# A change to a kernel

A Trainium2 kernel in raw Bass. Each change is traced through the code before it is run; then its result is given, and at the end why.

## The inputs

From the reference program:

~~~python
D_MODEL = 1024
BATCH = 1
SEQ = 1024
DEPTH = 1
CHUNK = 64
HEAD_DIM = 64
NORM_EPS = 1e-6
SB_HEADS = 4
SB_BLOCK = 128
SWA_HEADS = 4
SWA_KV_HEADS = 2
SWA_GROUP = SWA_HEADS // SWA_KV_HEADS
SWA_WINDOW = 128
SWA_WINDOW_CHUNKS = SWA_WINDOW // CHUNK
GLA_HEADS = 4
GLA_DK = 64
GLA_DV = 128
GLA_GATE_RANK = 16
GLA_GATE_TAU = 16.0
SB_W = SB_HEADS * HEAD_DIM
SWA_QW = SWA_HEADS * HEAD_DIM
SWA_KVW = SWA_KV_HEADS * HEAD_DIM
GLA_KW = GLA_HEADS * GLA_DK
GLA_VW = GLA_HEADS * GLA_DV
MIX_W = SB_W + SWA_QW + GLA_VW
IN_SPLITS = (SB_W, SB_W, SB_W, SWA_QW, SWA_KVW, SWA_KVW, GLA_KW, GLA_KW, GLA_VW, GLA_VW, GLA_GATE_RANK)
IN_W = sum(IN_SPLITS)
PEER_HEADS = 8
PEER_KEYS = 128
PEER_EXPERTS = PEER_KEYS * PEER_KEYS
PEER_DQ = 256
PEER_TOPK = 16
PEER_TOKEN_BLOCK = 128
kernel_name = "hybrid_sb_swa_gla_peer_trunk"
F32 = jnp.float32
_drawn_inputs = setup_inputs
def setup_inputs(seed: int = 0) -> dict:
    key = jax.random.key(seed)
    ks = jax.random.split(key, 20)
    n = jax.random.normal
    L, D = DEPTH, D_MODEL
    return {
        "x": n(ks[0], (BATCH, SEQ, D), F32),
        "c": n(ks[1], (BATCH, D), F32),
        "w_ada": n(ks[2], (L, D, 6 * D), F32) * (0.3 * D ** -0.5),
        "b_ada": n(ks[3], (L, 6 * D), F32) * 0.01,
        "g_norm_mix": 1.0 + 0.02 * n(ks[4], (L, D), F32),
        "w_in": n(ks[5], (L, D, IN_W), F32) * D ** -0.5,
        "g_q": 1.0 + 0.02 * n(ks[6], (L, HEAD_DIM), F32),
        "g_k": 1.0 + 0.02 * n(ks[7], (L, HEAD_DIM), F32),
        "sinks": 0.5 * n(ks[8], (L, SWA_HEADS), F32),
        "w_gla_a": n(ks[9], (L, GLA_GATE_RANK, GLA_KW), F32) * GLA_GATE_RANK ** -0.5,
        "b_gla_a": 0.01 * n(ks[10], (L, GLA_KW), F32),
        "g_mix_out": 1.0 + 0.02 * n(ks[11], (L, MIX_W), F32),
        "w_out": n(ks[12], (L, MIX_W, D), F32) * MIX_W ** -0.5,
        "g_norm_ffn": 1.0 + 0.02 * n(ks[13], (L, D), F32),
        "w_peer_q": n(ks[14], (L, D, PEER_HEADS * PEER_DQ), F32) * D ** -0.5,
        "peer_keys": n(ks[15], (L, 2, PEER_KEYS, PEER_DQ // 2), F32) * (PEER_DQ // 2) ** -0.5,
        "peer_u": n(ks[16], (L, PEER_EXPERTS, D), F32) * D ** -0.5,
        "peer_v": n(ks[17], (L, PEER_EXPERTS, D), F32),
    }
def setup_inputs(seed=0):
    import zlib
    import numpy as np
    out = dict(_drawn_inputs(seed))
    spreads = {}
    factors = {'b_ada': 3.414,
     'g_norm_mix': 6.988,
     'g_q': 8.0,
     'g_k': 8.0,
     'sinks': 8.0,
     'w_gla_a': 3.623,
     'b_gla_a': 64.0,
     'g_mix_out': 21.594,
     'g_norm_ffn': 26.198}
    for name, (base, spread) in spreads.items():
        noise = np.random.default_rng([zlib.crc32(name.encode()), seed]).standard_normal(out[name].shape)
        drawn = base * np.exp(spread * noise) if base else spread * noise
        out[name] = __import__('jax').numpy.asarray(drawn.astype(out[name].dtype))
    for name, factor in factors.items():
        out[name] = (out[name] * factor).astype(out[name].dtype)
    return out
~~~

## The kernel

This version passes the check below. Parts that the changes do not touch are left out, as marked.

~~~python
from contextlib import ExitStack
import numpy as np
import concourse.bass as bass
from concourse import mybir
F32 = mybir.dt.float32
F32R = mybir.dt.float32r
U32 = mybir.dt.uint32
ALU = mybir.AluOpType
ACT = mybir.ActivationFunctionType
AX = mybir.AxisListType
P = 128
T = 1024
NT = T // P
D = 1024
KD = D // P
HALF = 512
EPS = 1e-6
HD = 64
H = 4
DV = 128
CHUNK = 64
# ... lines 22 to 24 left out
KEYS = 128
TOPK = 16
# ... lines 27 to 31 left out
TM_SBV, TM_SWQ, TM_SWK, TM_SWV, TM_GV, TM_GG = 0, 256, 512, 640, 768, 1280
QKG = 6
SWA_ORDER = (0, 2, 1, 3)
NA = 4
NB_TILES = NT - NA
TA = NA * P
TBD = NB_TILES * P
PICKS = P * NA
class Steps:
    def __init__(self, eng, sem):
        self.eng, self.sem, self.n = eng, sem, 0
# ... lines 43 to 56 left out
def allocators(nc, ctx):
    def sb(name, shape, dt=F32):
        return ctx.enter_context(nc.sbuf_tensor(name, shape, dt))
    def ps(name, shape, dt=F32):
        return ctx.enter_context(nc.psum_tensor(name, shape, dt))
    def sem(name):
        TAKEN.append(nc.alloc_semaphore(name))
        return TAKEN[-1]
    return sb, ps, sem
class Norm:
    def __init__(self, nc, ctx, k, src, which, hi, lo, tag):
        sb, ps, sem = allocators(nc, ctx)
        self.nc, self.k, self.src, self.which, self.hi, self.lo = nc, k, src, which, hi, lo
        self.x = sb(tag + "x", [P, 4, D])
        self.square = sb(tag + "square", [P, D])
        self.ssq = sb(tag + "ssq", [P, NT])
        self.std = sb(tag + "std", [P, NT])
        self.rstd = sb(tag + "rstd", [P, NT])
        self.eps = sb(tag + "eps", [P, 1])
        self.xn = sb(tag + "xn", [P, 2, D])
        self.full = sb(tag + "full", [P, 2, KD, P])
        self.turned = ps(tag + "turned", [P, 2, KD, P])
        self.x_in = [sem(tag + f"x_in{b}") for b in range(4)]
        (self.ssq_ready, self.std_ready, self.rstd_ready, self.normed, self.turned_ready, self.full_ready,
         self.hi_ready, self.lo_ready, self.eps_ready) = map(
            sem, [tag + n for n in ("ssq_ready", "std_ready", "rstd_ready", "normed", "turned_ready", "full_ready",
                                    "hi_ready", "lo_ready", "eps_ready")])
    def columns(self, parts, n):
        per = NT // len(parts)
        return parts[n // per][:, :, n % per * P:(n % per + 1) * P]
# ... lines 87 to 99 left out
    def split_high(self, act, n):
        act.wait_ge(self.full_ready, n + 1)
        self.nc.scalar.activation(self.columns(self.hi, n), self.full[:, n % 2], ACT.Copy).then_inc(self.hi_ready, 1)
# ... lines 103 to 122 left out
    def split_low(self, pool, n):
        pool.wait_ge(self.hi_ready, n + 1)
        self.nc.gpsimd.tensor_tensor(self.columns(self.lo, n), self.full[:, n % 2],
                                     self.columns(self.hi, n).bitcast(F32), ALU.subtract).then_inc(self.lo_ready, 1)
# ... lines 127 to 176 left out
        sb, ps, sem = allocators(nc, ctx)
# ... lines 178 to 290 left out
        sb, ps, sem = allocators(nc, ctx)
# ... lines 292 to 374 left out
def stick_breaking(nc, k, d, fm, tm, o, w_out):
    units = [(h, j) for h in range(H) for j in range(NT - 1, -1, -1)]
    REST = slice(H * HD, D)
    SQRT_AT = NT + 1
    SCALE_AT = SQRT_AT + 3
    assert SCALE_AT + 2 * NT <= len(units)
    DEPTH = 3
# ... lines 382 to 385 left out
        sb, ps, sem = allocators(nc, ctx)
        soft = sb("sb_soft", [P, DEPTH, T])
        sp_sb = sb("sb_p", [P, 2, T])
        run = sb("sb_run", [P, 2, T])
# ... lines 390 to 595 left out
        sb, ps, sem = allocators(nc, ctx)
# ... lines 597 to 736 left out
        sb, ps, sem = allocators(nc, ctx)
# ... lines 738 to 931 left out
    def __init__(self, d, raw, arrived):
        self.d, self.raw, self.arrived = d, raw, arrived
# ... lines 934 to 936 left out
def project_out(nc, k, d, o, w_out, x1):
    with ExitStack() as ctx:
        sb, ps, sem = allocators(nc, ctx)
        full = sb("po_full", [P, 2, KD, P])
        hi = sb("po_hi", [P, KD, T], F32R)
        lo = sb("po_lo", [P, KD, T], F32R)
# ... lines 943 to 950 left out
        stored = [sem("po_stored0"), sem("po_stored1")]
# ... lines 952 to 957 left out
        with nc.Block() as block:
# ... lines 959 to 975 left out
            def _(act):
                def split_w(s):
                    act.wait_ge(w_in, 16 * (s + 1))
                    nc.scalar.activation(whi[:, s], raw[:], ACT.Copy).then_inc(whi_ready, 1)
                split_w(0)
                for n in range(NT):
# ... lines 982 to 986 left out
                    nc.scalar.activation(full[:, n % 2], turned[:, n % 2], ACT.Copy).then_inc(full_ready, 1)
                    act.wait_ge(full_ready, n + 1)
                    nc.scalar.activation(hi[:, :, n * P:(n + 1) * P], full[:, n % 2], ACT.Copy).then_inc(hi_ready, 1)
            @block.vector
            def _(dve):
# ... lines 992 to 994 left out
                def residual(n):
                    s, t = units[n]
                    dve.wait_ge(y_ready, n + 1)
                    nc.vector.tensor_tensor(gated[:, n % 2], y[:, n % 2], k.gate1[:, s * HALF:(s + 1) * HALF],
                                            ALU.mult).then_inc(gated_ready, 1)
# ... lines 1000 to 1003 left out
                for n in range(NT):
                    dve.wait_ge(hi_ready, n + 1)
                    at = slice(n * P, (n + 1) * P)
# ... lines 1007 to 1016 left out
            def _(pe):
                def turn(n):
# ... lines 1019 to 1025 left out
                for n, (s, t) in enumerate(units):
# ... lines 1027 to 1032 left out
                    for kk in range(KD):
                        for a, b in ((hi, whi), (hi, wlo), (lo, whi)):
                            mm = nc.tensor.matmul(y[:, n % 2], a[:, kk, t * P:(t + 1) * P], b[:, s, kk],
                                                  start=kk == 0 and a is hi and b is whi, stop=kk == KD - 1 and a is lo)
                    mm.then_inc(y_ready, 1)
# ... lines 1038 to 1064 stand in the diff
        self.load(sp, 1, 1)
    def load_and_store(self, sp, n, c, more):
        if more:
# ... lines 1068 to 1079 stand in the diff
            act.wait_ge(self.dots_ready, n - 1)
        self.nc.scalar.activation(self.uhi[:, c], self.u[:, c], ACT.Copy).then_inc(self.uhi_ready, 1)
    def split_low(self, eng, n, c, first):
        eng.wait_ge(self.uhi_ready, n + 1)
        if not first:
            eng.wait_ge(self.dots_ready, n - 1)
        eng.tensor_tensor(self.ulo[:, c], self.u[:, c], self.uhi[:, c].bitcast(F32),
                          ALU.subtract).then_inc(self.ulo_ready, 1)
    def dots(self, pe, n, c, first):
# ... lines 1089 to 1108 stand in the diff
        self.d = d
        self.raw, self.keys, self.iota = sb("ro_raw", [P, 2, KD, P]), sb("ro_keys", [P, 2, KEYS]), sb("ro_iota", [P, TOPK])
        self.w_in, self.const_in = sem("ro_w_in"), sem("ro_const_in")
    def load(self, sp):
        sp.dma_start(self.raw[:], self.d["w_peer_q"][0]).then_inc(self.w_in, 16)
        sp.dma_start(self.keys[:], self.d["peer_keys_T"]).then_inc(self.const_in, 16)
        sp.dma_start(self.iota[:], self.d["iota_rep"][:, 0:TOPK]).then_inc(self.const_in, 16)
def route(nc, k, d, hi, lo, first_T, second_T, gate_T, sparse, acts, inputs):
    ROWS = 3
    SHORT = 4
    WIDE = ROWS * TOPK
    CAND = WIDE + (TOPK - ROWS) * SHORT
    assert all((a + 1) * (b + 1) > TOPK for a in range(ROWS, TOPK) for b in range(SHORT, TOPK))
    LOWEST = -3.0e38
# ... lines 1123 to 1129 stand in the diff
        wlo = sb("ro_wlo", [P, 2, KD, P], F32R)
        qT = sb("ro_qT", [P, 2, T])
        score = sb("ro_score", [P, 2, NT, KEYS])
        rest = sb("ro_rest", [P, NT, KEYS])
# ... lines 1134 to 1144 left out
        pick = sb("ro_pick", [P, NT, TOPK, TOPK])
# ... lines 1146 to 1150 left out
        hi_ready, lo_ready, q_ready, qT_ready, s_ready, score_ready, score_used, shifted_ready, \
            exp_ready, vec = map(sem, ("ro_hi_ready", "ro_lo_ready", "ro_q_ready", "ro_qT_ready",
# ... lines 1153 to 1155 left out
        token_ready, expert_ready = sem("ro_token_ready"), sem("ro_expert_ready")
        LINKS = 26
        with nc.Block() as block:
            @block.sync
            def _(sp):
                ahead.load_first(sp)
                def chunks(h):
                    for c in range(PER_HEAD):
                        ahead.load_and_store(sp, PER_HEAD * h + c, c % 2, True)
# ... lines 1165 to 1167 left out
                with sp.Fori(1, PH - 1) as h:
                    sp.wait_ge(lo_ready, 2 * h + 2)
                    sp.dma_start(raw[:], d["w_peer_q"][bass.ds(h + 1, 1)].rearrange("a p b k c -> (a p) b k c")).then_inc(w_in, 16)
                    chunks(h)
                chunks(PH - 1)
                for n in range(PH * PER_HEAD, ROUTED):
                    ahead.load_and_store(sp, n, n % 2, n < ROUTED - 2)
                ahead.stores_done(sp, ROUTED)
            @block.gpsimd
            def _(pool):
                def split(h, p):
                    pool.wait_ge(hi_ready, 2 * h + p + 1)
                    nc.gpsimd.tensor_tensor(wlo[:, p], raw[:, p], whi[:, p].bitcast(F32),
                                            ALU.subtract).then_inc(lo_ready, 1)
                def head(h, last):
                    for c in range(PER_HEAD):
# ... lines 1184 to 1190 stand in the diff
                with pool.Fori(1, PH - 1) as h:
                    head(h, False)
                head(PH - 1, True)
                for n in range(PH * PER_HEAD, ROUTED):
                    ahead.split_low(pool, n, n % 2, False)
            @block.tensor
            def _(pe):
                pe.wait_ge(const_in, 32)
                def queries(h, p, first):
# ... lines 1200 to 1202 left out
                    for s in range(2):
                        at = slice(s * HALF, (s + 1) * HALF)
# ... lines 1205 to 1218 left out
                def dots(h, pair, first):
                    for c in range(2):
                        ahead.dots(pe, PER_HEAD * h + 2 * pair + c, c, first and pair == 0)
# ... lines 1222 to 1238 left out
                for n, src in enumerate((first_key, second_key, gate)):
                    dst = (q_ps[:], s_ps[:].rearrange("p t c -> p (t c)"), q_ps[:])[n]
# ... lines 1241 to 1248 left out
            def _(act):
                def split(h, p):
                    act.wait_ge(w_in, 16 * h + 16)
                    nc.scalar.activation(whi[:, p], raw[:, p], ACT.Copy).then_inc(hi_ready, 1)
                def head(h, first, last):
# ... lines 1254 to 1263 left out
                    def chunks(pair):
                        for c in range(2):
                            n, turn = PER_HEAD * h + 2 * pair + c, PER_HEAD // 2 * h + pair
                            ahead.gelu(act, n, c, turn, first and pair == 0)
                            ahead.split_high(act, n + 2, c, turn + 1, False)
# ... lines 1269 to 1303 left out
            def _(dve):
                def gates(h, count, signal=None):
# ... lines 1306 to 1313 left out
                def head(h, first):
                    base = 0 if first else h * LINKS - 3
                    done = [0]
                    def link(ins):
                        done[0] += 1
                        ins.then_inc(vec, 1)
                        dve.wait_ge(vec, base + done[0])
                        dve.nop(nofuse=True)
                    def top16(values, at, source, left, end=None):
                        for i in range(2):
                            src = left if i else source
                            part = slice(8 * i, 8 * i + 8)
                            for t in range(NT):
                                last = nc.vector.max(values[:, t, part], src[:, t])
                            link(last)
                            for t in range(NT):
                                last = nc.vector.max_index(at[:, t, part], values[:, t, part], src[:, t])
                            if i == 0:
                                for t in range(NT):
                                    last = nc.vector.match_replace(left[:, t], values[:, t, part], src[:, t], LOWEST)
# ... lines 1334 to 1339 left out
                    if not first:
                        gates(h - 1, base + done[0])
                        done[0] += 3
                        dve.wait_ge(vec, base + done[0])
                    for part, a, z, wide in ((cand[:, :, 0:WIDE], 0, ROWS, TOPK), (cand[:, :, WIDE:], ROWS, TOPK, SHORT)):
                        last = nc.vector.tensor_tensor(part.rearrange("p t (a b) -> p t a b", b=wide),
# ... lines 1346 to 1361 left out
                    for p, dst in ((0, first_key), (1, second_key)):
# ... lines 1363 to 1365 left out
                        link(nc.vector.tensor_tensor(pick[:], pick[:],
                                                     top_key[:, p].unsqueeze(2).to_broadcast([P, NT, TOPK, TOPK]),
                                                     ALU.mult))
                        link(nc.vector.tensor_reduce(dst[:, :, bass.ds(h * TOPK, TOPK)], pick[:], AX.X, ALU.add))
                    assert done[0] == LINKS - (3 if first else 0), done
                dve.wait_ge(const_in, 32)
                head(0, True)
                with dve.Fori(1, PH) as h:
                    head(h, False)
                gates(PH - 1, PH * LINKS - 3, picked)
                nc.vector.scalar_tensor_tensor(expert[:], second_key[:, 0:NA], float(KEYS), first_key[:, 0:NA],
# ... lines 1377 to 1500 stand in the diff
    ST = CH // 2
    NY = 2 * NB_TILES
    HELD = NY // 2
    PER = PICKS // ST
    assert PER == RING
    with ExitStack() as ctx:
        sb, ps, sem = allocators(nc, ctx)
        u = sb("ex_u", [P, 2, KD, P])
        uhi = sb("ex_uhi", [P, 2, KD, P], F32R)
        ulo = sb("ex_ulo", [P, 2, KD, P], F32R)
        v = sb("ex_v", [P, 2, D])
        vhi = sb("ex_vhi", [P, 2, 2, D], F32R)
        vlo = sb("ex_vlo", [P, 2, 2, D], F32R)
        g = sb("ex_g", [P, 2, TBD])
        act_sb = sb("ex_act", [P, 2, TBD])
# ... lines 1516 to 1527 stand in the diff
            y_ready, y_added, held_ready, zeroed, pick_weighted, row_added = map(sem, (
                "ex_uhi_ready", "ex_ulo_ready", "ex_vhi_ready", "ex_vlo_ready", "ex_dots_ready",
# ... lines 1530 to 1544 stand in the diff
                stage(s, s % 2, False, True)
        with nc.Block() as block:
            @block.sync
            def _(sp):
                def load_u(n, c):
                    sp.dma_start(u[:, c], one(d["peer_u"], n, "a p k i -> (a p) k i")).then_inc(u_in[c], 16)
                def load_v(n, c):
                    sp.dma_start(v[:, c], one(d["peer_v"], n, "a i d -> (a i) d")).then_inc(v_in[c], 16)
                def load_g(n, c):
                    if isinstance(n, int):
                        src = scratch[:, :, n].rearrange("b i t -> i b t")
                    else:
                        src = scratch[:, :, bass.ds(n, 1)].rearrange("b i j t -> i b (j t)")
                    sp.dma_start(g[:, c].rearrange("p (b t) -> p b t", b=NB), src).then_inc(g_in[c], 16)
# ... lines 1559 to 1563 left out
                for c in range(2):
                    sp.wait_ge(ulo_ready, c + 1)
                    load_u(2 + c, c)
                def stage(s, b, first, last):
                    for c in range(2):
                        n = 2 * s + c
                        if not last:
                            sp.wait_ge(ulo_ready, n + 3)
                            load_u(n + 4, c)
                        if not last or n + 2 < CH:
                            sp.wait_ge(weighted, n + 1)
                            load_g(n + 2, c)
                            sp.wait_ge(vlo_ready, n + 1)
                            load_v(n + 2, c)
                run(sp, stage)
# ... lines 1579 to 1581 left out
                for t in range(NT):
                    sp.wait_ge(result_ready, t + 1)
                    sp.dma_start(result[t * P:(t + 1) * P, :], total[:, t]).then_inc(stored, 16)
                sp.wait_ge(stored, 16 * NT)
# ... lines 1586 to 1613 stand in the diff
                    pe.wait_ge(uhi_ready, n + 1)
                    if not first:
                        pe.wait_ge(gelu_ready, n - 1)
                    for kk in range(KD):
                        for b in (hi, lo):
                            nc.tensor.matmul(dots[:, c], uhi[:, c, kk], b[:, kk], start=kk == 0 and b is hi, stop=False)
                    pe.wait_ge(ulo_ready, n + 1)
                    for kk in range(KD):
                        mm = nc.tensor.matmul(dots[:, c], ulo[:, c, kk], hi[:, kk], start=False, stop=kk == KD - 1)
# ... lines 1623 to 1640 left out
                def stage(s, b, first, last):
                    for c in range(2):
                        dot_products(2 * s + c, c, first and b == 0)
                        if not first or b:
                            outputs(s - 1, 1 - b, c, first, False)
# ... lines 1646 to 1649 left out
            def _(act):
                def split_u(n, c, turn, first):
                    act.wait_ge(u_in[c], 16 * turn + 16)
                    if not first:
                        act.wait_ge(dots_ready, n - 1)
                    nc.scalar.activation(uhi[:, c], u[:, c], ACT.Copy).then_inc(uhi_ready, 1)
                for c in range(2):
                    split_u(c, c, 0, True)
                def stage(s, b, first, last):
                    for c in range(2):
                        n = 2 * s + c
                        act.wait_ge(v_in[c], 16 * s + 16)
                        if not first:
                            act.wait_ge(held_ready, HELD * s - HELD)
                        nc.scalar.activation(vhi[:, b, c], v[:, c], ACT.Copy).then_inc(vhi_ready, 1)
                        act.wait_ge(dots_ready, n + 1)
                        if not first or b:
                            act.wait_ge(wlo_ready, n - 1)
                        nc.scalar.activation(act_sb[:, c], dots[:, c], ACT.Gelu).then_inc(gelu_ready, 1)
                        if not last or n + 2 < CH:
                            split_u(n + 2, c, s + 1, False)
                        act.wait_ge(weighted, n + 1)
                        nc.scalar.activation(whi[:, b, c], act_sb[:, c], ACT.Copy).then_inc(whi_ready, 1)
                run(act, stage)
            @block.vector
            def _(dve):
                def low_u(n, c, first):
# ... lines 1677 to 1679 left out
                    nc.vector.tensor_tensor(ulo[:, c], u[:, c], uhi[:, c].bitcast(F32), ALU.subtract).then_inc(ulo_ready, 1)
                def add(s, n, first):
                    dst = total[:, NA + (HELD + n) // 2, n % 2 * HALF:(n % 2 + 1) * HALF]
                    dve.wait_ge(y_ready, HELD * s + n + 1)
                    if first:
                        nc.vector.tensor_copy(dst, y[:, n % 2]).then_inc(y_added, 1)
                    else:
                        nc.vector.tensor_tensor(dst, dst, y[:, n % 2], ALU.add).then_inc(y_added, 1)
# ... lines 1688 to 1691 left out
                def weigh(s, c):
                    dve.wait_ge(g_in[c], 16 * s + 16)
                    dve.wait_ge(gelu_ready, 2 * s + c + 1)
                    nc.vector.tensor_tensor(act_sb[:, c], act_sb[:, c], g[:, c], ALU.mult).then_inc(weighted, 1)
                def low_weights(s, b, c):
                    dve.wait_ge(whi_ready, 2 * s + c + 1)
# ... lines 1698 to 1711 stand in the diff
                        dve.wait_ge(row_added, PER * s + i - NA + 1)
# ... lines 1713 to 1718 stand in the diff
                    opening = first and b == 0
                    weigh_picks(s, b, s // 2)
                    for c in range(2):
                        n = 2 * s + c
                        add_row(s, 4 * c, opening)
                        if not first:
                            dve.wait_ge(held_ready, HELD * s - HELD)
                        low_v(s, b, c)
                        add_row(s, 4 * c + 1, opening)
                        weigh(s, c)
                        if not last or n + 2 < CH:
                            low_u(n + 2, c, False)
                        low_weights(s, b, c)
                        if not opening:
                            add(s - 1, 2 * c, first)
                        add_row(s, 4 * c + 2, opening)
# ... lines 1735 to 1741 stand in the diff
                            at = slice(half * HALF, (half + 1) * HALF)
                            last = nc.vector.tensor_tensor(total[:, t, at], held[:, 2 * (t - NA) + half],
                                                           k.gate2[:, at], ALU.mult)
                    else:
                        last = nc.vector.tensor_tensor(total[:, t], total[:, t], k.gate2[:], ALU.mult)
                    last.then_inc(gated, 1)
# ... lines 1748 to 1750 left out
                dve.wait_ge(y_added, HELD * (ST - 1))
                dve.wait_ge(row_added, PICKS)
                for t in range(NT):
                    if t < HELD:
                        add(ST - 1, t, False)
                    if t == NA:
                        dve.wait_ge(held_ready, HELD * ST)
                        dve.wait_ge(y_added, HELD * ST)
# ... lines 1759 to 1761 left out
class Sparse:
    def __init__(self, nc, ctx):
        sb = allocators(nc, ctx)[0]
        self.token = sb("sp_token", [P, NA])
# ... lines 1766 to 1776 stand in the diff
        k.ident = sb("ident", [P, P])
        k.shift, k.scale = sb("shift", [P, 2, KD]), sb("scale", [P, 2, KD])
        k.gate2 = sb("gate2", [P, D])
        with ExitStack() as mix:
# ... lines 1781 to 1785 left out
            with ExitStack() as parts:
                with ExitStack() as normed:
                    hi, lo = (normed.enter_context(nc.sbuf_tensor(n, [P, KD, T], F32R, side="right"))
# ... lines 1789 to 1804 left out
        sparse = Sparse(nc, ctx)
        hi_b, lo_b = sb("h2_hi_b", [P, KD, TBD], F32R), sb("h2_lo_b", [P, KD, TBD], F32R)
        with ExitStack() as picks:
            sbp = allocators(nc, picks)[0]
            hi_a, lo_a = sbp("h2_hi_a", [P, KD, TA], F32R), sbp("h2_lo_a", [P, KD, TA], F32R)
            first_T, second_T, gate_T = (sbp(n, [P, TBD]) for n in ("first_T", "second_T", "gate_T"))
            with ExitStack() as routing:
# ... lines 1812 to 1818 stand in the diff
    def rep(a, shape):
        return np.ascontiguousarray(np.broadcast_to(a, shape))
    def col(a):
# ... lines 1822 to 1876 left out
~~~

## The check

Each version is built for the chip and then run in the instruction-level simulator with its race detector on. The run must end, and the outputs must be finite and agree with the reference within bounds. A version can fail by a data race, a semaphore race, a deadlock, NaN or inf, wrong values, a read of memory that it has not written, or a refusal by the build. The simulator fills memory that was never written with NaN and refuses most reads of bytes that still belong to an earlier tile. The race detector takes semaphore waits and drains, with what follows from them, as order. Queue order serves between TensorE's matmuls and transposes, except in the row-tile case below; on another engine it does not order a compute instruction's write after an earlier compute instruction's read, whatever the distance. It also counts as data races, when nothing orders them, two engines on one PSUM bank and 32-partition quadrant, reads included; two matmuls from different row tiles of one tiling mode into one bank and quadrant; and two Pool instructions in which different Q7 cores both read or both write the same 16 partitions, the cores being counted from each operand's start partition. A wait on an engine's compute instruction covers its earlier compute instructions. Most reads of SBUF or PSUM bytes last written under another tensor's name are refused, padding included.

## Change 1, to the kernel above

~~~diff
--- before.py
+++ after.py
@@ -1038,27 +1038,33 @@
                     if n + 2 < NT:
                         turn(n + 2)
 PER_HEAD = 6
-PER_STEP = 18
-STEPS = 4
 AFTER_HEADS = 8
 ROUTED = PH * PER_HEAD + AFTER_HEADS
-assert ROUTED + STEPS * PER_STEP == KEYS
+LEFT = KEYS - ROUTED
+PASSES = 2
+TP = TA // PASSES
+EARLY = 88
 class Ahead:
-    def __init__(self, nc, ctx, d, hi, lo, acts, tag, base):
+    def __init__(self, nc, ctx, d, hi, lo, acts, tag, wide):
         sb, ps, sem = allocators(nc, ctx)
-        self.nc, self.src, self.hi, self.lo, self.acts, self.base = nc, d["peer_u"], hi, lo, acts, base
+        self.nc, self.src, self.hi, self.lo, self.acts, self.wide = nc, d["peer_u"], hi, lo, acts, wide
+        self.stores = wide // TP
         self.u = sb(tag + "u", [P, 2, KD, P])
         self.uhi = sb(tag + "uhi", [P, 2, KD, P], F32R)
         self.ulo = sb(tag + "ulo", [P, 2, KD, P], F32R)
-        self.out = sb(tag + "act", [P, 2, TA])
-        self.ps = ps(tag + "dots", [P, 2, TA])
+        self.out = sb(tag + "act", [P, 2, wide])
+        self.ps = ps(tag + "dots", [P, 2, HALF])
         self.u_in = [sem(tag + "u_in0"), sem(tag + "u_in1")]
         self.stored = [sem(tag + "stored0"), sem(tag + "stored1")]
         self.uhi_ready, self.ulo_ready, self.dots_ready, self.gelu_ready = (
             sem(tag + n) for n in ("uhi_ready", "ulo_ready", "dots_ready", "gelu_ready"))
+    def chunk(self, n):
+        return n if self.stores == PASSES else ROUTED + n % LEFT
+    def columns(self, n):
+        return slice(0, TA) if self.stores == PASSES else slice(n // LEFT * TP, (n // LEFT + 1) * TP)
     def load(self, sp, n, c):
-        at = n + self.base
-        src = self.src[at] if isinstance(n, int) else self.src[bass.ds(at, 1)].rearrange("a p k i -> (a p) k i")
+        at = self.chunk(n)
+        src = self.src[at] if isinstance(at, int) else self.src[bass.ds(at, 1)].rearrange("a p k i -> (a p) k i")
         sp.dma_start(self.u[:, c], src).then_inc(self.u_in[c], 16)
     def load_first(self, sp):
         self.load(sp, 0, 0)
@@ -1068,12 +1074,15 @@
             sp.wait_ge(self.ulo_ready, n + 1)
             self.load(sp, n + 2, c)
         sp.wait_ge(self.gelu_ready, n + 1)
-        at = n + self.base
-        dst = self.acts[at] if isinstance(n, int) else self.acts[bass.ds(at, 1)].rearrange("a i t -> (a i) t")
-        sp.dma_start(dst, self.out[:, c]).then_inc(self.stored[c], 16)
-    def stores_done(self, sp, count):
+        at = self.chunk(n)
+        for i in range(self.stores):
+            part = i if self.stores == PASSES else n // LEFT
+            dst = self.acts[part][at] if isinstance(at, int) else \
+                self.acts[part][bass.ds(at, 1)].rearrange("a i t -> (a i) t")
+            sp.dma_start(dst, self.out[:, c, i * TP:(i + 1) * TP]).then_inc(self.stored[c], 16)
+    def stores_done(self, eng, count):
         for c in range(2):
-            sp.wait_ge(self.stored[c], 16 * count // 2)
+            eng.wait_ge(self.stored[c], 16 * self.stores * count // 2)
     def split_high(self, act, n, c, turn, first):
         act.wait_ge(self.u_in[c], 16 * turn + 16)
         if not first:
@@ -1089,20 +1098,21 @@
         pe.wait_ge(self.uhi_ready, n + 1)
         if not first:
             pe.wait_ge(self.gelu_ready, n - 1)
+        dst, cols = self.ps[:, c, 0:self.wide], self.columns(n)
         for kk in range(KD):
             for b in (self.hi, self.lo):
-                self.nc.tensor.matmul(self.ps[:, c], self.uhi[:, c, kk], b[:, kk],
+                self.nc.tensor.matmul(dst, self.uhi[:, c, kk], b[:, kk, cols],
                                       start=kk == 0 and b is self.hi, stop=False)
         pe.wait_ge(self.ulo_ready, n + 1)
         for kk in range(KD):
-            mm = self.nc.tensor.matmul(self.ps[:, c], self.ulo[:, c, kk], self.hi[:, kk],
+            mm = self.nc.tensor.matmul(dst, self.ulo[:, c, kk], self.hi[:, kk, cols],
                                        start=False, stop=kk == KD - 1)
         mm.then_inc(self.dots_ready, 1)
     def gelu(self, act, n, c, turn, first):
         act.wait_ge(self.dots_ready, n + 1)
         if not first:
-            act.wait_ge(self.stored[c], 16 * turn)
-        self.nc.scalar.activation(self.out[:, c], self.ps[:, c], ACT.Gelu).then_inc(self.gelu_ready, 1)
+            act.wait_ge(self.stored[c], 16 * self.stores * turn)
+        self.nc.scalar.activation(self.out[:, c], self.ps[:, c, 0:self.wide], ACT.Gelu).then_inc(self.gelu_ready, 1)
 class RouteInputs:
     def __init__(self, nc, ctx, d):
         sb, ps, sem = allocators(nc, ctx)
@@ -1123,7 +1133,7 @@
     with ExitStack() as ctx:
         sb, ps, sem = allocators(nc, ctx)
         first_key, second_key, gate = (sb(n, [P, NT, P]) for n in ("first_key", "second_key", "pick_gate"))
-        ahead = Ahead(nc, ctx, d, hi[0], lo[0], acts, "ra_", 0)
+        ahead = Ahead(nc, ctx, d, hi[0], lo[0], acts, "ra_", TA)
         expert = sb("ro_expert", [P, NA, P])
         raw, keys, iota, w_in, const_in = inputs.raw, inputs.keys, inputs.iota, inputs.w_in, inputs.const_in
         whi = sb("ro_whi", [P, 2, KD, P], F32R)
@@ -1184,7 +1194,9 @@
                         ahead.split_low(pool, PER_HEAD * h + c, c % 2, isinstance(h, int) and h == 0 and c < 2)
                         if c % 2 and c < 4 and not last:
                             split(h + 1, c // 2)
-                nc.gpsimd.iota(sparse.token[:], [[P, NA]], 0, 1, True).then_inc(token_ready, 1)
+                per = TP // P
+                for part in range(PASSES):
+                    nc.gpsimd.iota(sparse.token[:, part * per:(part + 1) * per], [[P, per]], 0, 1, True).then_inc(token_ready, 1)
                 for p in range(2):
                     split(0, p)
                 head(0, False)
@@ -1377,124 +1389,110 @@
                                                ALU.mult, ALU.add).then_inc(expert_ready, 1)
                 dve.wait_ge(expert_ready, 1)
                 dve.wait_ge(picked, 1)
-                dve.wait_ge(token_ready, 1)
+                dve.wait_ge(token_ready, PASSES)
                 nc.vector.tensor_copy(sparse.row[:].rearrange("p q t -> p t q"), expert[:])
                 for t in range(NA):
-                    nc.vector.tensor_scalar(sparse.place[:, :, t], expert[:, t], float(TA), sparse.token[:, t:t + 1],
+                    nc.vector.tensor_scalar(sparse.place[:, :, t], expert[:, t], float(TP), sparse.token[:, t:t + 1],
                                             ALU.mult, ALU.add)
                 nc.vector.tensor_copy(sparse.gate[:].rearrange("p q t -> p t q"), gate[:, 0:NA])
 TB = 64
 NB = TBD // TB
 TG = 8
-def gate_matrix(nc, d, hi, lo, first_T, second_T, gate_T, scratch, acts):
+def fetch(nc, acts, sparse, t, q):
+    part = t * P // TP
+    return nc.gpsimd.indirect_dma_start(
+        sparse.pick[:, q, t:t + 1], None, acts[part][:].rearrange("a i t -> (a i t)").unsqueeze(1),
+        bass.IndirectOffsetOnAxis(ap=sparse.place[:, q, t:t + 1], axis=0))
+def gate_matrix(nc, d, hi, lo, first_T, second_T, gate_T, scratch, acts, sparse):
     with ExitStack() as ctx:
         sb, ps, sem = allocators(nc, ctx)
-        ahead = Ahead(nc, ctx, d, hi, lo, acts, "ga_", ROUTED)
+        ahead = Ahead(nc, ctx, d, hi, lo, acts, "ga_", TP)
         iota = sb("gm_iota", [P, P])
         a_hot = sb("gm_a_hot", [P, 2, TG, P])
         b_hot = sb("gm_b_hot", [P, 2, TG, P])
         out = sb("gm_out", [P, 2, KEYS, TB])
         prod = ps("gm_prod", [P, 2, TG, P])
         stored = [sem("gm_stored0"), sem("gm_stored1")]
-        iota_in, a_hot_ready, prod_ready, placed, b_gated = map(sem, (
-            "gm_iota_in", "gm_a_hot_ready", "gm_prod_ready", "gm_placed", "gm_b_gated"))
+        iota_in, a_hot_ready, prod_ready, placed, b_gated, early_in = map(sem, (
+            "gm_iota_in", "gm_a_hot_ready", "gm_prod_ready", "gm_placed", "gm_b_gated", "gm_early_in"))
         GPB = TB // TG
-        GPI = 2 * GPB
-        assert STEPS == NB // 2
-        slots = [c * GPI // PER_STEP for c in range(PER_STEP)]
-        def chunks_at(g):
-            return [c for c, s in enumerate(slots) if s == g]
-        def lows_at(g):
-            return [c for c, s in enumerate(slots) if max(s - 1, 0) == g]
+        GROUPS = TBD // TG
+        FIRST = GROUPS * 5 // 8
+        JOBS = PASSES * LEFT
+        slots = [n * FIRST // LEFT if n < LEFT else FIRST + (n - LEFT) * (GROUPS - FIRST) // LEFT for n in range(JOBS)]
+        def jobs_at(g):
+            return [n for n, slot in enumerate(slots) if slot == g]
         with nc.Block() as block:
             @block.sync
             def _(sp):
                 sp.dma_start(iota[:], d["iota_rep"]).then_inc(iota_in, 16)
                 ahead.load_first(sp)
-                def chunks(step, last):
-                    for c in range(PER_STEP):
-                        ahead.load_and_store(sp, PER_STEP * step + c, c % 2, not last or c < PER_STEP - 2)
-                chunks(0, False)
-                with sp.Fori(1, STEPS - 1) as step:
-                    chunks(step, False)
-                chunks(STEPS - 1, True)
-                ahead.stores_done(sp, STEPS * PER_STEP)
+                for n in range(JOBS):
+                    ahead.load_and_store(sp, n, n % 2, n < JOBS - 2)
+                ahead.stores_done(sp, JOBS)
                 for b in range(2):
-                    sp.wait_ge(stored[b], 16 * STEPS)
+                    sp.wait_ge(stored[b], 16 * NB // 2)
             @block.gpsimd
             def _(pool):
-                def block_pair(step, first):
-                    for g in range(GPI):
-                        for c in lows_at(g):
-                            ahead.split_low(pool, PER_STEP * step + c, c % 2, first and c < 2)
-                block_pair(0, True)
-                with pool.Fori(1, STEPS) as step:
-                    block_pair(step, False)
+                for n in range(LEFT):
+                    ahead.split_low(pool, n, n % 2, n < 2)
+                ahead.stores_done(pool, LEFT)
+                for q in range(EARLY):
+                    for t in range(TP // P):
+                        fetch(nc, acts, sparse, t, q).then_inc(early_in, 16)
+                pool.wait_ge(early_in, 16 * EARLY * TP // P)
             @block.tensor
             def _(pe):
-                def block_pair(step, first):
-                    for g in range(GPI):
-                        pe.wait_ge(a_hot_ready, GPI * step + g + 1)
-                        pe.wait_ge(b_gated, GPI * step + g + 1)
-                        if not first or g >= 2:
-                            pe.wait_ge(placed, GPI * step + g - 1)
-                        for t in range(TG):
-                            mm = nc.tensor.matmul(prod[:, g % 2, t], a_hot[:, g % 2, t], b_hot[:, g % 2, t],
-                                                  start=True, stop=True)
-                        mm.then_inc(prod_ready, 1)
-                        for n in chunks_at(g):
-                            ahead.dots(pe, PER_STEP * step + n, n % 2, first and n < 2)
-                block_pair(0, True)
-                with pe.Fori(1, STEPS) as step:
-                    block_pair(step, False)
+                for g in range(GROUPS):
+                    pe.wait_ge(a_hot_ready, g + 1)
+                    pe.wait_ge(b_gated, g + 1)
+                    if g >= 2:
+                        pe.wait_ge(placed, g - 1)
+                    for t in range(TG):
+                        mm = nc.tensor.matmul(prod[:, g % 2, t], a_hot[:, g % 2, t], b_hot[:, g % 2, t],
+                                              start=True, stop=True)
+                    mm.then_inc(prod_ready, 1)
+                    for n in jobs_at(g):
+                        ahead.dots(pe, n, n % 2, n < 2)
             @block.scalar
             def _(act):
                 for c in range(2):
                     ahead.split_high(act, c, c, 0, True)
-                def block_pair(step, first, last):
-                    for g in range(GPI):
-                        b = g // GPB
-                        act.wait_ge(prod_ready, GPI * step + g + 1)
-                        if not first and g % GPB == 0:
-                            act.wait_ge(stored[b], 16 * step)
-                        at = slice(g % GPB * TG, (g % GPB + 1) * TG)
-                        nc.scalar.activation(out[:, b, :, at].rearrange("p j t -> p t j"), prod[:, g % 2],
-                                             ACT.Copy).then_inc(placed, 1)
-                        if g % GPB == GPB - 1:
-                            act.wait_ge(placed, GPI * step + g + 1)
-                            dst = scratch[2 * step + b] if isinstance(step, int) else \
-                                scratch[bass.ds(2 * step + b, 1)].rearrange("a p j t -> (a p) j t")
-                            act.dma_start(dst, out[:, b]).then_inc(stored[b], 16)
-                        for n in chunks_at(g):
-                            turn = PER_STEP // 2 * step + n // 2
-                            ahead.gelu(act, PER_STEP * step + n, n % 2, turn, first and n < 2)
-                            if not last or n < PER_STEP - 2:
-                                ahead.split_high(act, PER_STEP * step + n + 2, n % 2, turn + 1, False)
-                block_pair(0, True, False)
-                with act.Fori(1, STEPS - 1) as step:
-                    block_pair(step, False, False)
-                block_pair(STEPS - 1, False, True)
+                for g in range(GROUPS):
+                    block_of, b = g // GPB, g // GPB % 2
+                    act.wait_ge(prod_ready, g + 1)
+                    if g % GPB == 0 and block_of >= 2:
+                        act.wait_ge(stored[b], 16 * (block_of // 2))
+                    at = slice(g % GPB * TG, (g % GPB + 1) * TG)
+                    nc.scalar.activation(out[:, b, :, at].rearrange("p j t -> p t j"), prod[:, g % 2],
+                                         ACT.Copy).then_inc(placed, 1)
+                    if g % GPB == GPB - 1:
+                        act.wait_ge(placed, g + 1)
+                        act.dma_start(scratch[block_of], out[:, b]).then_inc(stored[b], 16)
+                    for n in jobs_at(g):
+                        ahead.gelu(act, n, n % 2, n // 2, n < 2)
+                        if n + 2 < JOBS:
+                            ahead.split_high(act, n + 2, n % 2, n // 2 + 1, False)
             @block.vector
             def _(dve):
                 dve.wait_ge(iota_in, 16)
                 numbers = iota[:].unsqueeze(1).to_broadcast([P, TG, P])
-                def block_pair(step, first):
-                    for g in range(GPI):
-                        at = bass.ds(2 * TB * step + TG * g, TG)
-                        def spread(a):
-                            return a.unsqueeze(2).to_broadcast([P, TG, P])
-                        if not first or g >= 2:
-                            dve.wait_ge(prod_ready, GPI * step + g - 1)
-                        for t in range(TG):
-                            token = bass.ds(2 * TB * step + TG * g + t, 1)
-                            last = nc.vector.tensor_scalar(b_hot[:, g % 2, t], iota[:], second_T[:, token],
-                                                           gate_T[:, token], ALU.is_equal, ALU.mult)
-                        last.then_inc(b_gated, 1)
-                        nc.vector.tensor_tensor(a_hot[:, g % 2], numbers, spread(first_T[:, at]),
-                                                ALU.is_equal).then_inc(a_hot_ready, 1)
-                block_pair(0, True)
-                with dve.Fori(1, STEPS) as step:
-                    block_pair(step, False)
+                for g in range(GROUPS):
+                    if g >= 2:
+                        dve.wait_ge(prod_ready, g - 1)
+                    for t in range(TG):
+                        token = slice(TG * g + t, TG * g + t + 1)
+                        last = nc.vector.tensor_scalar(b_hot[:, g % 2, t], iota[:], second_T[:, token],
+                                                       gate_T[:, token], ALU.is_equal, ALU.mult)
+                    last.then_inc(b_gated, 1)
+                    nc.vector.tensor_tensor(a_hot[:, g % 2], numbers,
+                                            first_T[:, TG * g:TG * g + TG].unsqueeze(2).to_broadcast([P, TG, P]),
+                                            ALU.is_equal).then_inc(a_hot_ready, 1)
+                    for n in jobs_at(g):
+                        if n == LEFT:
+                            dve.wait_ge(ahead.ulo_ready, LEFT)
+                        if n >= LEFT:
+                            ahead.split_low(nc.vector, n, n % 2, False)
 RING = 8
 def experts(nc, k, d, hi, lo, total, scratch, acts, sparse, x1, result):
     CH = KEYS
@@ -1516,12 +1514,12 @@
         whi = sb("ex_whi", [P, 2, 2, TBD], F32R)
         wlo = sb("ex_wlo", [P, 2, 2, TBD], F32R)
         ring = sb("ex_ring", [P, RING, D])
-        pick = sb("ex_pick", [P, P, NA])
         dots = ps("ex_dots", [P, 2, TBD])
         held = ps("ex_held", [P, HELD, HALF])
         y = ps("ex_y", [P, 2, HALF])
         u_in, v_in, g_in, pick_in = ([sem(f"ex_{n}_in{c}") for c in range(2)] for n in ("u", "v", "g", "pick"))
         row_in = [sem(f"ex_row_in{i}") for i in range(RING)]
+        rest_in, early_weighted = sem("ex_rest_in"), sem("ex_early_weighted")
         x1_in = [sem(f"ex_x1_in{i}") for i in range(RING)]
         gated, result_ready, stored = map(sem, ("ex_gated", "ex_result_ready", "ex_stored"))
         uhi_ready, ulo_ready, vhi_ready, vlo_ready, dots_ready, gelu_ready, weighted, whi_ready, wlo_ready, \
@@ -1530,15 +1528,26 @@
                 "ex_gelu_ready", "ex_weighted", "ex_whi_ready", "ex_wlo_ready", "ex_y_ready", "ex_y_added",
                 "ex_held_ready", "ex_zeroed", "ex_pick_weighted", "ex_row_added"))
         rows = d["peer_v"].rearrange("a i d -> (a i) d")
-        places = acts[:].rearrange("a i t -> (a i t)").unsqueeze(1)
-        picks, weights, gates = (a[:].rearrange("p q t -> p (q t)") for a in (sparse.place, pick, sparse.gate))
+        pick, gates = sparse.pick, sparse.gate
+        weights = pick[:].rearrange("p q t -> p (q t)")
         which = sparse.row[:].rearrange("p q t -> p (q t)")
+        QS = PER // NA
+        OWN = TP // P
+        REST = [(t, q) for q in range(EARLY, P) for t in range(OWN)]
+        PER_REST = 3
+        HALFWAY = ST // 4
+        assert PER_REST * (2 * HALFWAY - 2) >= len(REST) and QS * 2 * HALFWAY <= EARLY
         def one(a, n, pattern):
             return a[n] if isinstance(n, int) else a[bass.ds(n, 1)].rearrange(pattern)
-        def run(eng, stage):
+        def run(eng, stage, halfway=None):
             stage(0, 0, True, False)
             stage(1, 1, True, False)
-            with eng.Fori(1, ST // 2 - 1) as pair:
+            with eng.Fori(1, HALFWAY) as pair:
+                for b in range(2):
+                    stage(2 * pair + b, b, False, False)
+            if halfway:
+                halfway()
+            with eng.Fori(HALFWAY, ST // 2 - 1) as pair:
                 for b in range(2):
                     stage(2 * pair + b, b, False, False)
             for s in range(ST - 2, ST):
@@ -1586,28 +1595,29 @@
             @block.gpsimd
             def _(pool):
                 def element(s, i):
-                    nc.gpsimd.indirect_dma_start(
-                        weights[:, i:i + 1], None, places,
-                        bass.IndirectOffsetOnAxis(ap=picks[:, i:i + 1], axis=0)).then_inc(pick_in[s % 2], 16)
+                    fetch(nc, acts, sparse, OWN + i % OWN, QS * s + i // OWN).then_inc(pick_in[s % 2], 16)
                 def row(s, i):
                     nc.gpsimd.indirect_dma_start(
                         ring[:, i], None, rows,
                         bass.IndirectOffsetOnAxis(ap=which[:, RING * s + i:RING * s + i + 1], axis=0)
                     ).then_inc(row_in[i], 16)
                 for i in range(PER):
-                    element(0, i)
+                    if i < PER // 2:
+                        element(0, i)
                     row(0, i)
-                for i in range(PER):
-                    element(1, PER + i)
+                for i in range(PER // 2):
+                    element(1, i)
                 for s in range(ST):
                     for i in range(RING):
                         if s + 1 < ST:
                             pool.wait_ge(row_added, RING * s + i + 1)
                             row(s + 1, i)
-                        if s + 2 < ST:
+                        if s + 2 < ST and i % 2 == 0:
                             if i == 0:
                                 pool.wait_ge(pick_weighted, s + 1)
-                            element(s + 2, PER * (s + 2) + i)
+                            element(s + 2, i // 2)
+                        elif i // 2 < PER_REST and PER_REST * s + i // 2 < len(REST):
+                            fetch(nc, acts, sparse, *REST[PER_REST * s + i // 2]).then_inc(rest_in, 16)
             @block.tensor
             def _(pe):
                 def dot_products(n, c, first):
@@ -1698,14 +1708,20 @@
                     nc.vector.tensor_tensor(wlo[:, b, c], act_sb[:, c], whi[:, b, c].bitcast(F32),
                                             ALU.subtract).then_inc(wlo_ready, 1)
                 def weigh_picks(s, b, turn):
-                    at = bass.ds(PER * s, PER)
-                    dve.wait_ge(pick_in[b], 16 * PER * turn + 16 * PER)
-                    nc.vector.tensor_tensor(weights[:, at], weights[:, at], gates[:, at], ALU.mult).then_inc(pick_weighted, 1)
+                    at = bass.ds(QS * s, QS)
+                    dve.wait_ge(pick_in[b], 16 * (PER // 2) * turn + 16 * (PER // 2))
+                    nc.vector.tensor_tensor(pick[:, at, OWN:NA], pick[:, at, OWN:NA], gates[:, at, OWN:NA],
+                                            ALU.mult).then_inc(pick_weighted, 1)
+                def weigh_own(a, z):
+                    nc.vector.tensor_tensor(pick[:, a:z, 0:OWN], pick[:, a:z, 0:OWN], gates[:, a:z, 0:OWN],
+                                            ALU.mult).then_inc(early_weighted, 1)
                 def add_row(s, i, first):
                     t = i % NA
                     dve.wait_ge(row_in[i], 16 * s + 16)
                     if i == 0:
                         dve.wait_ge(pick_weighted, s + 1)
+                    if first and i == 0:
+                        dve.wait_ge(early_weighted, 1)
                     if first and i < NA:
                         dve.wait_ge(zeroed, 1)
                     else:
@@ -1713,6 +1729,7 @@
                     nc.vector.scalar_tensor_tensor(total[:, t], ring[:, i], weights[:, bass.ds(PER * s + i, 1)],
                                                    total[:, t], ALU.mult, ALU.add).then_inc(row_added, 1)
                 nc.vector.memset(total[:, 0:NA], 0.0).then_inc(zeroed, 1)
+                weigh_own(0, EARLY)
                 for c in range(2):
                     low_u(c, c, True)
                 def stage(s, b, first, last):
@@ -1735,7 +1752,11 @@
                         add_row(s, 4 * c + 3, opening)
                         if not opening:
                             add(s - 1, 2 * c + 1, first)
-                run(dve, stage)
+                def rest():
+                    dve.wait_ge(rest_in, 16 * len(REST))
+                    weigh_own(EARLY, P)
+                    dve.wait_ge(early_weighted, 2)
+                run(dve, stage, rest)
                 def finish(t):
                     if t in range(NA, NA + HELD // 2):
                         for half in range(2):
@@ -1766,11 +1787,12 @@
         self.row = sb("sp_row", [P, P, NA], U32)
         self.place = sb("sp_place", [P, P, NA], U32)
         self.gate = sb("sp_gate", [P, P, NA])
+        self.pick = sb("sp_pick", [P, P, NA])
 def trunk(nc, d, out):
     TAKEN.clear()
     x1 = nc.dram_tensor("x1_scratch", [T, D], F32)
     gates = nc.dram_tensor("gate_scratch", [NB, P, KEYS, TB], F32)
-    acts = nc.dram_tensor("act_scratch", [KEYS, P, TA], F32)
+    acts = [nc.dram_tensor(f"act_scratch{i}", [KEYS, P, TP], F32) for i in range(PASSES)]
     with ExitStack() as ctx:
         sb, ps, sem = allocators(nc, ctx)
         k = Kept()
@@ -1812,7 +1834,7 @@
                 first = RouteInputs(nc, routing, d)
                 modulated_norm(nc, k, x1, 1, (hi_a, hi_b), (lo_a, lo_b), "n2_", first.load)
                 route(nc, k, d, (hi_a, hi_b), (lo_a, lo_b), first_T, second_T, gate_T, sparse, acts, first)
-            gate_matrix(nc, d, hi_a, lo_a, first_T, second_T, gate_T, gates, acts)
+            gate_matrix(nc, d, hi_a, lo_a, first_T, second_T, gate_T, gates, acts, sparse)
         total = sb("total", [P, NT, D])
         experts(nc, k, d, hi_b, lo_b, total, gates, acts, sparse, x1, out)
 def _layout(inputs):
~~~

### Trace

1. The hunks, in order.
 - Constants: ROUTED=56, LEFT=72, PASSES=2, TP=256, EARLY=88.
 - `Ahead` takes `wide`. `out` is [P,2,wide], `ps` is [P,2,HALF], and `chunk`, `columns` and `stores` are new. Store counts are scaled by `stores`.
 - `dots`/`gelu` use 0:wide and a column slice.
 - route: `wide`=TA, two iotas, `token_ready` waited at 2, place scaled by TP.
 - `fetch` is new. `gate_matrix` is unrolled to 64 groups and 144 jobs, Pool fetches early, and DVE does the later low splits.
 - experts: `ex_pick` goes, `rest_in` and `early_weighted` come, Pool fetches are reshaped, and `run` is split with a `halfway` call.
 - `sparse.pick` is added, and `acts` becomes two DRAM tensors.

2. Route stores. `stores`=512//256=2. For each chunk, SP issues two DMAs, out[:,c,0:256] to acts[0] and out[:,c,256:512] to acts[1], each +16 on `stored[c]`. `gelu` waits `16 * self.stores * turn`. At n=2, turn 1, that is 32, both halves of chunk 0. Chunk 2's stores follow gelu 2, so no other increments can make up the 32. `stores_done(sp, 56)` gives 16*2*56//2=896 = 28 chunks times 32. The Fori index reaches only `chunk(n)=n` and the `stores == PASSES` branch, so `n // LEFT` is never taken on a register. Exact.

3. Places. Each iota writes token[:, 2*part+j]=128j+p. place = expert*256+token, with maximum 16383*256+255=4194303, exact in fp32 (below 2^24). In `fetch`, t=0,1 give part 0 and t=2,3 part 1, and flat index (a*128+i)*256+tok matches acts[part]. DVE waits `token_ready` for 2, so both iotas are covered; they write separate columns from the same start partition. No index leaves the tensor.

4. Gate jobs. `stores`=1. n=0..71 map to chunks 56..127, columns 0:256, part 0; n=72..143 map to the same chunks, columns 256:512, part 1. With the route, both tensors are full. slots: n=0 at group 0, n=71 at 71*40//72=39, n=72 at 40, n=143 at 40+71*24//72=63. All 144 jobs are placed in ascending order. The PSUM output is 256 fp32 inside bank c, and `start` is on its first matmul only. `prod` takes four banks, dots two.

5. Does the change of low-split engine leave `ulo_ready` ambiguous? Pool makes increments 1..72. DVE at n==72 runs `dve.wait_ge(ahead.ulo_ready, LEFT)` before its first, so 73 and up come only from DVE. That wait also orders DVE's write of ulo[0] after Pool's job 70. For PE's reads, `eng.wait_ge(self.dots_ready, n - 1)` waits 71, so dots 70 are done. ACT rewrites uhi for n+2 only after dots_ready n+1, and dots n waited ulo n+1, so the DVE reader has finished. SP reloads u after ulo n+1, and that low split itself waited uhi n+1. The ambiguity does not arise.

6. Is there a cycle with DVE in the job chain? Group 40 holds jobs 72, 73, 74. DVE issues b_hot and a_hot of group 40 first, then low 72 (needs split_high 72, which ACT issues after gelu 70, group 38 or 39). PE does prod 40, then dots 72 on ulo 73. ACT places 40, then gelu 72, then split_high 74. DVE's low 74 needs uhi 75 and dots_ready 73, both produced from that chain. PE dots 74 needs gelu_ready 73 (gelu 72), available. In the last group, jobs 141..143 repeat it with no split after 143. PE's `placed, g - 1` needs ACT only through group g-2. SP's store of n needs gelu n, and its load n+2 needs ulo n+1, both earlier in the chain. No cycle.

7. Block stores: block 2 at g=16 waits stored[0]>=16, block 7 at g=56 waits stored[1]>=48. The final wait is 64 = four blocks. b_hot and a_hot are reused after `prod_ready, g - 1`, prod after `placed, g - 1`. These counts agree.

8. Early fetch: Pool waits `stored[c]` >= 16*72//2=576 on both. Could job 72's store fill the count in place of job 70's? `gelu` 72 waits stored[0]>=576 itself, so at most one store per slot is in flight. The wait therefore means all pass 0 landed; the Trainium skill says only the full DMA increment means the data has landed. Concurrent pass 1 stores go to act_scratch1, another tensor. Chunks 0..55 were landed by the route's `stores_done`. Then 88*2=176 DMAs add 2816, and Pool waits 16*88*256//128=2816. Destinations pick[:, q<88, 0:2] are distinct. The Trainium skill warns of too many descriptors for the Pool carveout as a hang cause; it is framed for complex patterns, and these are single-column gathers, so it leaves only a small doubt.

9. Experts' Pool. QS=2, OWN=2, REST has 40*2=80 entries, HALFWAY=16. The asserts give 3*30=90>=80 and 64<=88. Per stage `element(s, i)` for i=0..3 fetches q=2s+i//2, t=2+i%2: exactly the stage's four later columns. In the loop i=0,2,4,6 do elements; i=1,3,5 do REST[3s..3s+2]; s=26 issues 78 and 79, and 80 is refused by the length test. At s=62,63 even i fall to the elif, but 186 exceeds 80. All 80 are issued, with sum 1280 on `rest_in`.

10. `pick_in[b]`: 4 DMAs of 16 per stage. DVE waits 64*turn+64; stage s+2 is fetched only after `pick_weighted, s + 1`, so counts of two stages do not mix. s=0 waits 64, s=63 (turn 31) waits 2048 = 32*64. Closed by that wait.

11. Weights. `weights[:, 8s+i]` is q=2s+i//4, t=i%4. Columns 2,3 come from weigh_picks (wait pick_weighted s+1 at i=0). Columns 0,1 for q<88 come from `weigh_own(0, EARLY)`, and `early_weighted, 1` is waited at stage 0, i=0, before any read. Stages 0..31 reach q=63. `rest()` then runs after the first Fori (stages 2..31), waits 1280, weighs q=88..127 and waits early_weighted 2. Stage 44 is the first to need q=88. Each own element is multiplied once.

12. Does `rest()` deadlock? REST's last DMAs are at Pool s=26, needing row_added 26*8+4=212 and pick_weighted 27; by stage 31's end DVE has added 256 rows and weighed 32. It proceeds. Meanwhile Pool's DMAs touch columns 2:4 while weigh_own touches 0:2: interleaved but disjoint bytes.

13. `run` on other engines: stages 0,1, then pairs 1..15, then 16..30, then 62,63: the same 64 stages.

14. Names and space. `sparse.pick` is written by DMAs under its own name before every read, and lives across route, `gate_matrix` and experts. It adds 2 KiB in route; printed route tensors total roughly 178 KiB with the left-out ones unknown. `gate_matrix` returns 2 KiB from `out`; experts swap one name for the other. Growth is small. `nc.vector` as `eng` supplies wait_ge and tensor_tensor, both legal on SBUF operands.

15. Weighing: no fault survived. The riskiest new access is Pool's read of act_scratch0 during `gate_matrix`, closed by `ahead.stores_done(pool, LEFT)`; next is DVE taking over ulo, closed by the wait on LEFT. The remaining doubt is 176 unpaced gathers and unseen allocations. The forecast is a pass.

Verdict before the run: it passes the check (chance of passing: 83 in 100).

### Result

The version passed the check. It also gave the right result on a Trainium2 chip.

## Why change 1 passed

A near version deadlocked:

~~~text
DeadlockException: Deadlock detected!
simulate(): machine quiescent with 5 timeline(s) still parked — deadlock:
  Core 0: DVE waits for ACT, ACT waits for PE, PE waits for DVE.
  The program has branches, so an instruction said to be still to come may never run.
  Core 0: DVE is stuck at I-15120 (EventSemaphore, just before kernel.py:1095): ga_uhi_ready (Sem142) is 74 and must be >= 75. ACT I-14236 (Activation, kernel.py:1090) would add 1, but comes 5 instructions after I-14229, where ACT is stuck; 69 more instructions would add to it.
[cut]
~~~

From that version to this one:

~~~diff
--- before.py
+++ after.py
@@ -1423,6 +1423,4 @@
         def jobs_at(g):
             return [n for n, slot in enumerate(slots) if slot == g]
-        def lows_at(g, a, z):
-            return [n for n, slot in enumerate(slots) if max(slot - 1, 0) == g and a <= n < z]
         with nc.Block() as block:
             @block.sync
@@ -1491,8 +1489,9 @@
                                             first_T[:, TG * g:TG * g + TG].unsqueeze(2).to_broadcast([P, TG, P]),
                                             ALU.is_equal).then_inc(a_hot_ready, 1)
-                    for n in lows_at(g, LEFT, JOBS):
+                    for n in jobs_at(g):
                         if n == LEFT:
                             dve.wait_ge(ahead.ulo_ready, LEFT)
-                        ahead.split_low(nc.vector, n, n % 2, False)
+                        if n >= LEFT:
+                            ahead.split_low(nc.vector, n, n % 2, False)
 RING = 8
 def experts(nc, k, d, hi, lo, total, scratch, acts, sparse, x1, result):
~~~

DVE both feeds PE its `a_hot` groups and, for jobs 72 and up, makes the low splits that PE's `ahead.dots` needs, so its place in program order is where this could break most easily. With `slots`, group 40 holds jobs 72, 73 and 74.

The near version placed each split one group early: `max(slot - 1, 0) == g` puts low 74 in DVE's group 39. That split waits `uhi_ready` >= 75, which is `split_high` 74. ACT issues it only after `gelu` 72 in group 40, behind `prod_ready` >= 41. PE needs `a_hot_ready` >= 41 for that product, and DVE makes it only after group 39's splits. The message fits: `ga_uhi_ready` is 74 and must be 75, DVE waits for ACT, ACT for PE, PE for DVE. ACT's stuck wait is likely the one on `prod_ready`.

Here `for n in jobs_at(g):` keeps low 74 in group 40, after both of that group's one-hot writes. PE can then finish product 40, and dots 72 after low 72; ACT reaches `gelu` 72 and `split_high` 74. The deciding rule comes from the code: each engine issues in program order and blocks at its wait.

The trace in hindsight. The forecast was right. Step 6 decided it: it put jobs 72, 73, 74 in group 40, saw that DVE writes b_hot and a_hot first, and followed `uhi_ready` 75 back through `gelu` 72; these are the links that the near version closed into a cycle. Step 15 ranked Pool's read of act_scratch0 above the DVE takeover, though the takeover is where the near version failed. Steps 8 and 15 left open the 176 unpaced gathers, and step 14 the left-out allocations; the pass, with the right result on the chip, settles both for this version.

To carry over. When a split moves onto an engine that also feeds an earlier stage of the same group, list which jobs share a group and check that each split's wait can be met without a later group of that same engine.
